# A change to a kernel

A Trainium2 kernel in raw Bass. Each change is traced through the code before it is run; then its result is given, and at the end why.

## The inputs

From the reference program:

~~~python
D_MODEL = 1024
BATCH = 1
SEQ = 256
DEPTH = 2
N_MIXERS = 2
SSM_EXPAND = 2
SSM_D_INNER = SSM_EXPAND * D_MODEL
SSM_HEADDIM = 64
SSM_N_HEADS = SSM_D_INNER // SSM_HEADDIM
SSM_N_GROUPS = 8
SSM_HEADS_PER_GROUP = SSM_N_HEADS // SSM_N_GROUPS
SSM_D_STATE = 128
SSM_CONV_K = 4
SSM_CHUNK = 128
SSM_CONV_DIM = SSM_D_INNER + 2 * SSM_N_GROUPS * SSM_D_STATE
SSM_IN_DIM = SSM_D_INNER + SSM_CONV_DIM + SSM_N_HEADS
ATTN_HEAD_DIM = 64
ATTN_N_HEADS = D_MODEL // (2 * ATTN_HEAD_DIM)
ATTN_V_DIM = 2 * ATTN_HEAD_DIM
ATTN_QKV_DIM = 3 * D_MODEL
ROT_DIM = ATTN_HEAD_DIM // 4
ROPE_THETA = 500000.0
Q_BLOCK = 128
MOE_GROUPS = 4
MOE_EXPERTS_PER_GROUP = 8
MOE_N_EXPERTS = MOE_GROUPS * MOE_EXPERTS_PER_GROUP
MOE_TOP_K = 2
MOE_D_FF = 512
MOE_BLOCK = 128
DEEPNORM_ALPHA = (2 * DEPTH) ** 0.25
DEEPNORM_BETA = (8 * DEPTH) ** -0.25
NORM_EPS = 1e-5
N_SSM_LAYERS = (DEPTH + N_MIXERS - 1) // N_MIXERS
N_ATTN_LAYERS = DEPTH // N_MIXERS
N_META = 16
EXPAND = 2
BLOCK = 128
def setup_inputs(seed=0):
    out = dict(first_inputs(seed))
    for name, value in second_inputs(seed + 1).items():
        if name != "x":
            out[name + "_2"] = value
    return out
def setup_inputs(seed=0):
    import zlib
    import numpy as np
    out = dict(_drawn_inputs(seed))
    spreads = {}
    factors = {'ssm_d': 5.437,
     'ssm_norm_w': 3.256,
     'attn_lam_k2': 3.53,
     'attn_subln_w': 5.825,
     'norm_g_2': 6.636,
     'mla_g_q_lat_2': 8.0,
     'mla_g_kv_lat_2': 8.0,
     'mla_g_qn_2': 8.0,
     'mla_g_kn_2': 8.0,
     'swa_g_qn_2': 8.0,
     'swa_g_kn_2': 8.0,
     'swa_sink_2': 8.0,
     'lru_b_a_2': 64.0,
     'lru_b_x_2': 63.924,
     'lru_conv_b_2': 8.0}
    for name, (base, spread) in spreads.items():
        noise = np.random.default_rng([zlib.crc32(name.encode()), seed]).standard_normal(out[name].shape)
        drawn = base * np.exp(spread * noise) if base else spread * noise
        out[name] = jnp.asarray(drawn.astype(out[name].dtype))
    for name, factor in factors.items():
        out[name] = (out[name] * factor).astype(out[name].dtype)
    return out
~~~

## The kernel

This version passes the check below. Parts that the changes do not touch are left out, as marked.

~~~python
import itertools
import math
from contextlib import ExitStack
import numpy as np
import concourse.bass as bass
from concourse import mybir
ALU = mybir.AluOpType
ACT = mybir.ActivationFunctionType
AXX = mybir.AxisListType.X
F32 = mybir.dt.float32
BF16 = mybir.dt.bfloat16
I32 = mybir.dt.int32
U32 = mybir.dt.uint32
U16 = mybir.dt.uint16
NSLOT = 8
# ... lines 16 to 42 left out
    def __init__(self, sem, keys, after=None):
        self.sem, self.keys, self.raised, self.after = sem, list(keys), 0, after
# ... lines 45 to 49 left out
    def up(self, *key):
        assert self.keys[self.raised] == key, (self.keys[self.raised], key)
        assert not self.after or self.after.raised == len(self.after.keys)
        self.raised += 1
        return self.sem, 1
# ... lines 55 to 59 left out
    def up(self):
        self.n += 1
        return self.sem, 1
class Banks:
    def __init__(self, banks):
        self.banks, self.i, self.gone, self.at = list(banks), 0, {}, {}
    def take(self, key, gone):
        b = self.banks[self.i % len(self.banks)]
        self.i += 1
        before, self.gone[id(b)], self.at[key] = self.gone.get(id(b)), gone, b
        return b, before
# ... lines 71 to 81 left out
        self.gone[id(b)] = gone
# ... lines 83 to 91 left out
def area(t, at, shape):
    n = int(np.prod(shape))
    ap = t[:, at:at + n]
    if len(shape) == 2:
        ap = ap.rearrange("p (a b) -> p a b", a=shape[0])
    elif len(shape) == 3:
        ap = ap.rearrange("p (a b c) -> p a b c", a=shape[0], b=shape[1])
    elif len(shape) == 4:
        ap = ap.rearrange("p (a b c d) -> p a b c d", a=shape[0], b=shape[1], c=shape[2])
    return ap
# ... lines 102 to 110 left out
def build(nc, A, out):
    ctx = ExitStack()
    with ctx:
# ... lines 114 to 119 left out
        def then(before, *ranges):
            return Sig(before.sem, each(*ranges), before)
        ps = [ctx.enter_context(nc.psum_tensor(f"ps{i}", [128, 512], F32)) for i in range(8)]
        ring_t = sb("ring", [128, NSLOT, 4096])
# ... lines 124 to 138 left out
        xT, hm = xl[:, 0:3072].rearrange("p (k t) -> p k t", k=8), xl[:, 3072:4096]
# ... lines 140 to 153 left out
        def kview(k, n, n0=0, w=None):
            return lambda v: v[:, 0:k * n].rearrange("p (k n) -> p k n", k=k)[:, :, n0:n0 + (w or n)]
        def src(w, r0, r1, c0, c1):
            return w[r0:r1, c0:c1].rearrange("(k p) n -> p k n", p=128)
        def project(e, bout, lhs, rhs, ks, start=True, stop=True):
# ... lines 159 to 162 left out
        G8, U8, H8 = range(8), range(8), range(8)
# ... lines 164 to 169 left out
        turned = Sig(sem("turned"), [(s, t, n) for s in ("m0", "f0", "m1") for t in range(2) for n in range(2)])
        xT_in = Sig(sem("xT_in"), turned.keys)
# ... lines 172 to 180 left out
        mm_z, zs_in, cs_in = sig("mm_z", G8), sig("zs_in", G8), sig("cs_in", G8)
        tr_x, mm_cb, xd_in, Bl_in = sig("tr_x", G8), sig("mm_cb", G8), sig("xd_in", G8), sig("Bl_in", G8)
        mm_seg, acT_in, dec_d = sig("mm_seg", range(2)), sig("acT_in", range(1)), sig("dec_d", G8, range(2))
        rows_out, rows_in = sem("rows_out"), [sem("rows_in0"), sem("rows_in1")]
        x_in, first_in = [sem("x_in"), rows_out], [sem("first_in"), small_in]
        dec_e, dec_in = sig("dec_e", G8, range(2)), sig("dec_in", G8)
# ... lines 187 to 197 left out
        listed, tabled = sig("listed", L2, (-1, 0, 1) + tuple(range(2, NE // 2, 2))), then(acum_mm, L2)
# ... lines 199 to 208 left out
        gained = then(conv, L2, ("w", 0, 1))
        tail_in, aside_in = first_in[0], sem("aside_in")
        x_pe, x_dve, x_act, x_dma = sem("x_pe"), sem("x_dve"), sem("x_act"), sem("x_dma")
# ... lines 212 to 221 stand in the diff
        qkT_in = Sig(sem("qkT_in"), qkT_mm.keys)
        sc_mm, sc_max, sc_exp = sig("sc_mm", H8, range(2)), sig("sc_max", H8), sig("sc_exp", H8, range(2))
        p_in, pT_mm, pT_in, av_mm, av_in = (sig(n, H8) for n in ("p_in", "pT_mm", "pT_in", "av_mm", "av_in"))
# ... lines 225 to 227 left out
        spl_abs, spl_ln = then(dt_abs, range(1)), then(dt_ln, range(1))
        ZR = [(0, 2), (0, 0), (0, 1), (1, 2), (1, 0), (1, 1)]
        z_sq, z_var, z_rs = Sig(y_sq.sem, ZR, y_sq), Sig(y_var.sem, ZR, y_var), Sig(sem("z_rs"), ZR)
        mz_in, mzT_in = then(ygT_in, range(1)), then(cs_in, range(1))
        mx_in = then(mzT_in, range(1))
# ... lines 233 to 236 left out
        lat_in, lat_m = then(mz_in, range(2), range(2)), then(off_in, (0, 1))
        kp_in, hm_zero = then(dtA_in, range(1)), then(sl_rs, range(1))
        cleared = then(hm_zero, range(1))
        padded = then(cleared, range(1))
# ... lines 241 to 243 left out
        rz_mm, rz_in = then(mm_S, range(2)), then(sc_max, range(2))
        eg_mm, eg_in = then(rz_mm, range(16)), then(expa_e, range(16))
# ... lines 246 to 249 left out
        pq_m, pk_m, kp_u = then(dte_d, range(4, 8)), then(e_sub, (4,)), sig("kp_u", range(4))
        NR = [(0, 0), (1, 0)] + [x for u in range(1, 8) for x in ([(0, u), (1, u)] if u <= 4 else [(0, u)])]
        nr_sq, nr_var, nr_rs, nr_in = (Sig(sem(n), NR) for n in ("nr_sq", "nr_var", "nr_rs", "nr_in"))
        TU = [(i, u, j) for i, u in NR for j in range(3 if u < 4 else 2)]
# ... lines 254 to 260 stand in the diff
        tp_a = sig("tp_a", U8, range(2), range(3))
        ev_mm, ev_in, mv_in = sig("ev_mm", U8, range(2)), sig("ev_in", U8, range(2)), then(acT_in, range(4))
        EO = [(0, 8, 0, 0), (0, 8, 1, 0), (0, 0, 2, 0)] + [
# ... lines 264 to 266 left out
        eo_in = Sig(sem("eo_in"), [(0, 0), (0, 1), (0, 2), (1, 2), (1, 0), (1, 1)])
        oc_mm, og_mm, lr_mm = then(mm_conv, G8, range(2)), then(mm_z, G8, range(2)), then(tr_x, G8, G8)
        OUT = ((0, 0, 0, 512), (0, 1, 0, 512), (1, 0, 0, 512), (1, 1, 0, 256), (1, 1, 256, 256))
# ... lines 270 to 278 stand in the diff
                self.sems = [sem(f"slot{i}") for i in range(NSLOT)] + [rows_in[0]]
                self.arrived, self.gone, self.chunks = [0] * NSLOT + [16 * 3], [None] * (NSLOT + 1), {}
                self.order = list(range(NSLOT + 1))
            def add(self, key, pieces, gone, slots=NSLOT):
                s = next(x for x in self.order if x < slots)
                self.last(s)
                self.arrived[s] += 16 * pieces
                self.chunks[key] = (s, self.arrived[s], self.gone[s])
                self.gone[s] = gone
# ... lines 288 to 290 left out
            def view(self, *key):
                s = self.chunks[key][0]
                return xl[:, :] if s == NSLOT else ring_t[:, s, :]
# ... lines 294 to 296 left out
            def before(self, *key):
                return self.chunks[key][2]
        ring = Ring()
# ... lines 300 to 305 left out
        ring.add(("sum",), 0, out_mm("p5"))
        WO = [(0, 0, "c21"), (1, 1, "p3"), (0, 1, "p7"), (1, 0, "p4")]
        for hf, n, last in WO:
            ring.add(("wo", hf, n), 1, out_mm(last))
        def ring_moe(l):
            ring.last(NSLOT)
            ring.order.insert(6, ring.order.pop())
            ring.gone[NSLOT] = qkv_mm(1, 2, 1) if l else mm_z(7)
            for p in P16:
                for name, done in (("mg", gate_mm), ("mu", up_mm), ("md", dn_mm)):
                    for a in range(2):
                        if (name, p, a) not in ASIDE:
                            ring.add((name, l, p, a), 2 if (name, p, a) == PARTED or (name, l, p, a) == EARLY else 1,
                                     done(l, p, a), NSLOT + 1)
# ... lines 320 to 330 stand in the diff
        ring.add(("lat", 0), 1, lat_mm(1, 0), E)
        ring.add(("lat", 1), 1, lat_mm(1, 1), E)
        ring.add(("eg", 0), 1, eg_mm(3), E)
# ... lines 334 to 360 left out
        t1, t2 = m(2, 32), m(2, 32)
# ... lines 362 to 383 left out
        mx, mi, s4, mxg, shift = m(2, 8), m(2, 8), m(2, 8), m(2, 8), m(40)
# ... lines 385 to 388 left out
        S = m(2, 2, 128)
# ... lines 390 to 408 left out
        gx, hx, hTx = area(big, 2048, (512,)), area(big, 2560, (512,)), area(big, 3072, (4, 128))
# ... lines 410 to 415 left out
        qs, ks_, vs_ = m(2, 512), m(2, 512), [m(2, 512), m(2, 512)]
        ae = [m(2, 384), m(2, 384)]
        aT, osb = [m(3, 128), m(3, 128)], m(4, 2, 128)
# ... lines 419 to 424 stand in the diff
        s2 = [m(3, 2), m(3, 2)]
        mxn, sm, esk = [m(3), m(3)], [m(3), m(3)], m(3)
        spl, sp2, sp3 = m(32), m(32), m(32)
        zt = [area(work, 4608 + t * 1024, (1024,)) for t in range(3)]
        xTu = [area(work, 4608 + t * 1024, (8, 128)) for t in range(2)]
        zdiag = [area(work, 6656 + t * 128, (128,)) for t in range(2)]
        zjunk = [area(big, 1024 + i * 512, (512,)) for i in range(4)]
# ... lines 432 to 434 left out
        lat, junk = area(work, m.at, (3, 704)), area(work, m.at + 2112, (384,))
# ... lines 436 to 438 left out
        tail = ring_t[:, NSLOT - 2:NSLOT, :].rearrange("p s n -> p (s n)")
# ... lines 440 to 452 left out
        rr, tu, hf = [m(2, 2, 272), m(2, 2, 272)], m(2, 2, 272), m(2, 2, 272)
# ... lines 454 to 459 left out
        def oflat(hf, n, c0=0, c1=3072):
# ... lines 461 to 472 left out
        ab, eb, ob = Banks(ps), Banks(ps), Banks(ps)
# ... lines 474 to 481 left out
        def tensor_in(e, g, part):
# ... lines 483 to 507 left out
            else:
                if j == 0:
                    e.wait_ge(*zs_in(g - 1))
# ... lines 511 to 528 left out
        def tensor_scan(e, g, part):
            i = g % 2
            BT, CT = cs[:, i, 2, :], cs[:, i, 3, :]
            if part == 0:
                e.wait_ge(*cs_in(g))
                if g:
                    e.wait_ge(*yv_in(g - 1))
                    e.wait_ge(*dec_in(g - 1))
# ... lines 537 to 546 left out
            elif part == 1:
                if g == 0:
                    e.wait_ge(consts, 48)
                    e.wait_ge(*dte_d(0))
                    e.wait_ge(*zs_in(0))
                    for t in range(2):
# ... lines 553 to 558 left out
                        last.then_inc(*mm_seg.up(t))
                e.wait_ge(*xd_in(g))
                e.wait_ge(*Bl_in(g))
# ... lines 562 to 564 left out
            elif part == 2:
                e.wait_ge(*dec_in(g))
# ... lines 567 to 582 left out
        def tensor_mix(e, name):
            lhs, rhs = {
# ... lines 585 to 590 left out
            elif name == "p5":
                e.wait_ge(*mix("s1"))
            elif name == "p2":
                e.wait_ge(*ring("wo", 1, 0))
                e.wait_ge(*zs_in(7))
            elif name == "p6":
                e.wait_ge(*mix("t2"))
            elif name == "p3":
                e.wait_ge(*mix("s4"))
            elif name == "p7":
                e.wait_ge(*mix("r12"))
# ... lines 602 to 605 left out
        def tensor_last_group(e, name, t, n):
            if name == "c11":
                e.wait_ge(*ygT_in(7))
            elif name == "c22":
                e.wait_ge(*dec_d(7, 1))
                e.wait_ge(*ring("wo", 1, 1))
            elif name == "c12":
                e.wait_ge(*mix("r22"))
            else:
                e.wait_ge(*mix("c11"))
                e.wait_ge(*mix("t4"))
# ... lines 617 to 620 left out
        def tensor_router(e, l, bank, turn, idle):
# ... lines 622 to 624 left out
            for t in range(2):
                for n in range(2):
                    e.wait_ge(*(gained(l, n) if t else ln_out(s, t, n)))
                    tensor_turn(e, s, t, n, turn[n])
                if t == 0:
                    e.wait_ge(*gained(l, "w"))
                    e.matmul(bank[0][:, 128:168], ones[:, :], wsum, start=True, stop=True)
                for n in range(2):
                    e.wait_ge(*xT_in(s, t, n))
# ... lines 634 to 642 left out
        def tensor_ranks(e, l, bank, counts, idle, spent=None):
# ... lines 644 to 651 left out
            e.matmul(bank[:, 32:64], triS, mk[:, 1, :], start=False, stop=True).then_inc(*rank_mm.up(l, 1))
# ... lines 653 to 709 left out
        def tensor_hidden(e, l, p):
# ... lines 711 to 721 left out
            for name, b, done in (("mg", gate_b, gate_mm), ("mu", up_b, up_mm)):
# ... lines 723 to 730 left out
                for a in range(2):
# ... lines 732 to 745 left out
                    for k in range(4):
                        if (name, p, k) == ("mg", 2, 2):
                            e.wait_ge(*xg1(l, 2 + a))
                        if (name, p, a, k) == ("mg", 1, 0, 2):
                            last.then_inc(*done.up(l, 1, -1))
# ... lines 751 to 753 left out
                    last.then_inc(*done.up(l, p, a))
# ... lines 755 to 841 left out
        X_PE = [(t, what) for t in range(2) for what in ("u", "T", "d0", "d1")]
        X_DVE = [(t, what) for t in range(2) for what in ("x", "h", "hT")] + [(2, "shift"), (2, "back")]
        X_ACT = [(t,) for t in range(2)]
# ... lines 845 to 901 left out
        def scalar_crowded(e, l, i, x):
            xp, xd, xa = Sig(x_pe, X_PE), Sig(x_dve, X_DVE), Sig(x_act, X_ACT)
            for t in range(2):
# ... lines 905 to 907 left out
                e.activation(gx, ps[0][:, :], ACT.Silu).then_inc(*xa.up(t))
        def vector_crowded(e, l, i, x):
            xp, xd, xa = Sig(x_pe, X_PE), Sig(x_dve, X_DVE), Sig(x_act, X_ACT)
            for t in range(2):
                e.wait_ge(*xa(t))
# ... lines 913 to 928 left out
        def tensor_qkv(e, hg, w, t, ks=range(8)):
            if t == 0 and ks[0] == 0:
                e.wait_ge(*ring("qkv", hg, w))
            if ks[0] == 0:
                b, gone = ab.take(("qkv", hg, w, t), qkv_in(hg, w, t))
                if gone:
                    e.wait_ge(*gone)
            wv = kview(8, 512)(ring.view("qkv", hg, w))
            last = project(e, ab["qkv", hg, w, t][:, :], lambda k: xT[:, k, t * 128:(t + 1) * 128],
# ... lines 938 to 943 stand in the diff
            for hp in range(2):
                b, gone = ab.take(("qkT", hg, w, hp), qkT_in(hg, w, hp))
                if gone:
# ... lines 947 to 952 left out
        def tensor_scores(e, hd):
            hg, hh = hd // 4, hd % 4
            bb = []
            for c in range(2):
                b, gone = ab.take(("sc", hd, c), sc_exp(hd, c))
# ... lines 958 to 980 left out
        def tensor_values(e, hd):
# ... lines 982 to 986 left out
            e.wait_ge(*qkv_in(hg, 2, 1))
# ... lines 988 to 1000 left out
        def tensor_attn_out(e, half, t, n, hps=(0, 1)):
# ... lines 1002 to 1006 left out
            if t + n == 0 and hps[0] == 0:
                e.wait_ge(*ring("ao", half))
            wv = kview(4, 1024)(ring.view("ao", half))[:, :, n * 512:(n + 1) * 512]
# ... lines 1010 to 1016 left out
        def tensor_attention(e):
            for t in range(2):
                if t == 0:
                    tensor_warm(e, row_b[0], 12)
                for n in range(2):
# ... lines 1022 to 1038 stand in the diff
            tensor_scores(e, 0)
            tensor_scores(e, 1)
            tensor_qkv(e, 1, 0, 0)
# ... lines 1042 to 1077 left out
        def meta_proj(e, b, lhs, rhs, ks, cols, start=True, stop=True):
# ... lines 1079 to 1132 left out
        def tensor_rows(e, name, u, wv, cols, evict, evict_m, done):
            for t in range(3):
# ... lines 1135 to 1141 left out
                last.then_inc(*done.up(u, t))
# ... lines 1143 to 1242 left out
        def tensor_even_scores(e, u, j):
# ... lines 1244 to 1248 left out
            for t in range(2):
# ... lines 1250 to 1254 left out
                e.matmul(b[:, far], identb, swm[:, t, far], start=False, stop=True,
                         skip_group_check=True).then_inc(*es_mm.up(u, j, t))
# ... lines 1257 to 1314 left out
        def tensor_even_out(e, n, k0, t, part=None, between=0):
# ... lines 1316 to 1328 left out
            first, final = k0 == 0 and ks[0] == 0, k0 == 8 and ks[-1] == 7
# ... lines 1330 to 1452 left out
        def tensor_odd_first(e, name, c0, c1):
            e.wait_ge(*ring("ow", 0))
            wv = kview(8, 512)(ring.view("ow", 0))
            done, gone_in, skip = (oc_mm, oc_in, 0) if name == "oc" else (og_mm, og_in, 16)
# ... lines 1457 to 1497 left out
        def tensor_odd_mix(e, name):
            lhs, rhs = {
                "p1": (yo(0, 0), oo(0, 0)), "p5": (ysum2, None), "p2": (yo(0, 1), oo(1, 0)), "p6": (yo(0, 0), oo(0, 0)),
                "p3": (yo(0, 1), oo(1, 1)), "p7": (yo(1, 0), oo(0, 1)), "p4": (yo(1, 1), oo(1, 0))}[name]
            first = name in ("p1", "p5", "p2", "p4")
# ... lines 1503 to 1506 left out
            if name == "p1":
                e.wait_ge(*ring("oo", 0, 0))
                e.wait_ge(*y_in(5))
            elif name == "p5":
                e.wait_ge(*odd_mix("s1"))
            elif name == "p2":
                e.wait_ge(*ring("oo", 1, 0))
            elif name == "p6":
                e.wait_ge(*odd_mix("t2"))
            elif name == "p3":
                e.wait_ge(*odd_mix("s4"))
            elif name == "p7":
                e.wait_ge(*odd_mix("r12"))
            elif name == "p4":
                e.wait_ge(*odd_mix("t4"))
            for k in range(6):
                w = rhs[:, k, :] if rhs is not None else wsum2[k // 4][:, k % 4 * 512:k % 4 * 512 + 512]
                last = e.matmul(eb["oo", OB[name]][:, :], lhs[:, k, :], w, start=first and k == 0, stop=k == 5,
                                skip_group_check=True)
# ... lines 1526 to 1540 left out
        def tensor_odd(e):
# ... lines 1542 to 1556 left out
            e.wait_ge(*y_in(6))
            tensor_odd_late(e, (12, 13))
            e.wait_ge(*y_in(7))
# ... lines 1560 to 1572 left out
                        tensor_mix(e, ("p1", "p5", "p2", "p6")[part])
# ... lines 1574 to 1600 left out
        def scalar_turned(e, s, t, n, bank):
            e.wait_ge(*turned(s, t, n))
            e.copy((xR if s[0] == "m" else xT)[:, 4 * n:4 * n + 4, t * 128:(t + 1) * 128],
                   bank[:, :].rearrange("p (k t) -> p k t", k=4)).then_inc(*xT_in.up(s, t, n))
# ... lines 1605 to 1611 left out
        def scalar_z(e, g):
# ... lines 1613 to 1615 left out
            e.activation(zs[:, g % 2].rearrange("p t n -> p (t n)"), ps[7][:, :], ACT.Silu).then_inc(*zs_in.up(g))
# ... lines 1617 to 1619 left out
        def scalar_mamba(e):
# ... lines 1621 to 1624 left out
            e.activation(t1, t1, ACT.Exp, scale=-1.0).then_inc(*as_.up())
            e.wait_ge(*as_())
            e.activation(t2, t1, ACT.Ln, bias=1.0).then_inc(*dt_ln.up(0))
            e.wait_ge(*mm_z(0))
            e.activation(zs[:, 0, 0], ps[7][:, 0:256], ACT.Silu).then_inc(*as_.up())
            e.activation(zs[:, 0, 1], ps[5][:, 0:256], ACT.Silu).then_inc(*zs_in.up(0))
# ... lines 1631 to 1635 left out
            for g in range(8):
# ... lines 1637 to 1639 left out
                e.copy(Bl, ps[1][:, 0:128]).then_inc(*Bl_in.up(g))
                for t in range(2):
                    e.wait_ge(*dec_d(g, t))
# ... lines 1643 to 1652 left out
                e.copy(S0, ps[6][:, 0:256]).then_inc(*S0_in.up(g))
# ... lines 1654 to 1670 left out
        def scalar_mixed(e, l, turn):
# ... lines 1672 to 1682 left out
            e.activation(s4[:, :, 4], s4[:, :, 3], ACT.Exp).then_inc(*e_exp.up(l))
# ... lines 1684 to 1694 left out
        def scalar_moe(e, l):
            e.wait_ge(*ln_out(f"m{l}", 1, 1))
            e.copy(hb[:, 0], h[:, 0:2, :]).then_inc(*hb1_in.up(l))
            scalar_gathered(e, l, 0)
            for p in P16:
# ... lines 1700 to 1706 left out
                e.copy(hT, th_b[:, :].rearrange("p (f s) -> p f s", f=4)).then_inc(*hT_in.up(l, p))
# ... lines 1708 to 1723 left out
                if p == 0:
                    e.wait_ge(*rest_in(l))
                    e.copy(hb[:, 1], rest).then_inc(*hb2_in.up(l))
# ... lines 1727 to 1729 left out
                if p == 2:
                    scalar_gathered(e, l, 4)
            crowded(e, l, scalar_crowded, x_act, X_ACT, x_go_act, v)
# ... lines 1733 to 1738 stand in the diff
                e.copy((qT, kT)[w][hg][:, 2 * hp:2 * hp + 2, :],
                       ab["qkT", hg, w, hp][:, :].rearrange("p (j t) -> p j t", j=2)).then_inc(*qkT_in.up(hg, w, hp))
        HALF = (slice(0, 128), slice(128, 384))
        def scalar_scores(e, hd):
            i = hd % 2
            e.wait_ge(*sc_max(hd))
            for c in range(2):
                b = ab["sc", hd, c]
# ... lines 1747 to 1750 left out
        def scalar_turned_p(e, hd):
            e.wait_ge(*pT_mm(hd))
            e.copy(aT[hd % 2], ab["pT", hd][:, 0:384].rearrange("p (a b) -> p a b", a=3)).then_inc(*pT_in.up(hd))
        def scalar_values(e, hd):
            b = ab["av", hd]
            e.wait_ge(*av_mm(hd))
            e.copy(osb[:, hd % 4], b[:, 0:256].rearrange("p (t e) -> p t e", t=2)).then_inc(*as_.up())
# ... lines 1758 to 1760 left out
        def scalar_subln(e, hg, hp):
            e.wait_ge(*oT_mm(hg, hp))
            at = 4 * hg + 2 * hp
            e.activation(oT[:, at:at + 2, :], ab["oT", hg, hp][:, :].rearrange("p (h t) -> p h t", h=2),
                         ACT.Copy, scale=C("subln")).then_inc(*oT_in.up(hg, hp))
# ... lines 1766 to 1772 stand in the diff
            load_ln(e, 2)
            e.wait_ge(*ang_in(0))
# ... lines 1775 to 1786 stand in the diff
            scalar_scores(e, 0)
            scalar_scores(e, 1)
            scalar_qkv(e, 1, 0, 0)
# ... lines 1790 to 1822 left out
        def scalar_proj_q(e, u, rows=(0, 1, 2)):
            for t in rows[0:3 if u == 0 else 2]:
                e.wait_ge(*pq_mm(u, t))
                b = eb["pq", u, t]
                if u < 4:
                    e.copy(UQ[:, t, :, :], b[:, 0:384].rearrange("p (j d) -> p j d", j=2)).then_inc(*pq_in.up(u, t))
                else:
                    e.copy(UQ[:, t, :, 0:128], two(b, 0)).then_inc(*pq_in.up(u, t))
        def scalar_proj_kv(e, u):
            for t in range(2 if u else 3):
# ... lines 1833 to 1835 left out
                e.copy(UK[:, t, :, 0:128], kv4[:, :, 0:128] if u < 4 else two(b, 0)).then_inc(*as_.up())
                e.copy(VM if t == 2 else vb[u % 2][:, t, :, :], kv4[:, :, 128:256] if u < 4 else two(b, 256)).then_inc(*pk_in.up(u, t))
# ... lines 1838 to 1850 left out
        def scalar_turned_unit(e, i, u):
            N, RR, M = ((QN, QR, QM), (KN, KR, KM))[i]
            n = 256 if 0 < u < 4 else 272
            for j in range(3 if u < 4 else 2):
                e.wait_ge(*tu_mm(i, u, j))
                b, to = eb["tu", i, u, j], N[u % 2][:, j, :] if j < 2 else RR[u % 2]
                if u == 0:
                    e.copy(M[:, j, :, :], b[:, 256:384].rearrange("p (u t) -> p u t", u=4)[:, :, 0:16]).then_inc(*as_.up())
                if i and j == 1 and 0 < u < 4:
                    e.wait_ge(*tu_in(1, 0, 2))
                    e.copy(N[u % 2][:, :, 256:272], M[:, 0:2, u, :]).then_inc(*as_.up())
                if i and j == 2 and 0 < u:
                    e.copy(RR[u % 2][:, 256:272], M[:, 2, u, :]).then_inc(*as_.up())
                e.copy(to[:, 0:n], b[:, 0:n]).then_inc(*tu_in.up(i, u, j))
# ... lines 1865 to 1873 left out
        def scalar_even_turned_p(e, u, j):
            for kt in range(3):
                r, nk = (mrows(j), 16) if kt == 2 else (slice(0, 128), 128)
                e.wait_ge(*tp_mm(u, j, kt))
                e.copy(pt[j][r, kt, :], eb["tp", u, j, kt][0:nk, 0:272]).then_inc(*tp_a.up(u, j, kt))
# ... lines 1879 to 1889 left out
        def scalar_even(e):
            e.copy(xT[:, :, 256:272], mzT[:, :, :]).then_inc(*mx_in.up(0))
# ... lines 1892 to 1974 left out
        def scalar_odd_gate(e, cb):
            if cb > 1:
                e.wait_ge(*y_in(cb - 2))
            for j in range(2):
                e.wait_ge(*og_mm(cb, j))
                e.activation(sgt[cb % 2][:, j, 16:272], eb["og", cb, j][:, 0:256], ACT.Silu).then_inc(*og_in.up(cb, j))
        def scalar_root(e, cb):
            e.wait_ge(*sq_in(cb))
            e.activation(tt[cb % 2], tt[cb % 2], ACT.Sqrt).then_inc(*rt_in.up(cb))
        def scalar_odd(e):
            scalar_odd_gate(e, 0)
            for cb in range(8):
                i = cb % 2
                if cb > 1:
                    e.wait_ge(*b_in(cb - 2))
                for x, (ki, j, r) in enumerate(each(range(2), range(2), range(2))):
                    e.wait_ge(*lr_mm(cb, x))
                    e.activation((rr, ii)[ki][i][:, j, r, 16 * r:272], eb["lr", cb, x][:, 16 * r:272], ACT.Sigmoid,
                                 bias=C(("ba", "bx")[ki], 16 * r + 2 * cb + j)).then_inc(*lr_in.up(cb, x))
                e.wait_ge(*lr_in(cb, 3))
                if cb > 1:
                    e.wait_ge(*y_in(cb - 2))
                for dst, scale, done in ((tt[i], spl, lt_in), (aa[i], sp3, la_in)):
                    for j, r in each(range(2), range(2)):
# ... lines 1999 to 2001 left out
                        a.then_inc(*(done.up(cb) if j and r else as_.up()))
# ... lines 2003 to 2038 left out
            e.tensor_tensor(ya(1, 0), ya(0, 0), ya(1, 0), ALU.subtract).then_inc(*mix.up("s3"))
            e.wait_ge(x_in[0], 48)
            e.wait_ge(*out_mm("p1"))
            e.scalar_tensor_tensor(out=hpart(0, 0), in0=hpart(0, 0), scalar=ALPHA, in1=oacc["p1"][:, :], op0=ALU.mult,
                                   op1=ALU.add).then_inc(*mix.up("r11"))
            e.wait_ge(*mix("s3"))
            e.tensor_tensor(ya(0, 0), ysum, ya(0, 0), ALU.subtract).then_inc(*mix.up("s2"))
            e.wait_ge(*mix("t3"))
            e.tensor_tensor(wflat(0, 0), wflat(0, 1), wflat(0, 0), ALU.add).then_inc(*mix.up("t2"))
            e.wait_ge(*out_mm("p5"))
            e.scalar_tensor_tensor(out=hpart(1, 1), in0=hpart(1, 1), scalar=ALPHA, in1=oacc["p5"][:, :], op0=ALU.mult,
                                   op1=ALU.add).then_inc(*mix.up("r22"))
# ... lines 2051 to 2053 left out
            e.tensor_tensor(ya(0, 1), ya(0, 1), ya(0, 0), ALU.subtract).then_inc(*mix.up("s4"))
            e.wait_ge(*mix("t2"))
            e.tensor_tensor(wflat(1, 0), wflat(1, 0), wflat(0, 0), ALU.subtract).then_inc(*mix.up("t4"))
        def vector_mixed_rows(e):
            def add(name, done, t, n, before):
                e.wait_ge(*out_mm(done))
                e.wait_ge(*mix(before))
                e.tensor_tensor(hpart(t, n), hpart(t, n), oacc[done][:, :], ALU.add).then_inc(*mix.up(name))
# ... lines 2062 to 2132 left out
                    e.tensor_tensor(wsumv, wflat(0, 1), wflat(0, 0), ALU.subtract).then_inc(*mix.up("t1"))
# ... lines 2134 to 2136 left out
                    e.tensor_tensor(wflat(0, 1), wflat(1, 1), wflat(0, 1), ALU.subtract).then_inc(*mix.up("t3"))
# ... lines 2138 to 2140 left out
                    e.tensor_tensor(ysum, ya(1, 0), ya(1, 1), ALU.add).then_inc(*mix.up("s1"))
# ... lines 2142 to 2206 left out
        def vector_ln_gain(e, s, t):
            e.wait_ge(ln_in, 16 * {"m0": 1, "f0": 3, "m1": 4, "f1": 6}[s])
            for n, c_ in enumerate((slice(0, 512), slice(512, 1024))):
                e.scalar_tensor_tensor(out=h[:, t, c_], in0=macc[t][n][:, :] if s[0] == "f" else h[:, t, c_],
                                       scalar=mv[:, t, 0:1], in1=lnb[:, 0, c_],
                                       op0=ALU.subtract, op1=ALU.mult).then_inc(*vs.up())
# ... lines 2213 to 2222 left out
        def vector_ln_mixed(e, l, acc, done):
# ... lines 2224 to 2227 left out
            e.tensor_reduce(wsum, w8.rearrange("p k n -> p n k"), AXX, ALU.add).then_inc(*gained.up(l, "w"))
# ... lines 2229 to 2237 left out
            for n in range(2):
                c_ = slice(512 * n, 512 * n + 512)
                e.scalar_tensor_tensor(out=h[:, 1, c_], in0=h[:, 1, c_], scalar=mv[:, 1, 0:1], in1=lnb[:, 0, c_],
                                       op0=ALU.subtract, op1=ALU.mult).then_inc(*gained.up(l, n))
# ... lines 2242 to 2246 left out
        def vector_route(e, l, bank):
            iota, ingroup = R("iota")[:, 0:32], R("ingroup")
            for t in range(2):
# ... lines 2250 to 2252 left out
                if t == 0:
                    e.tensor_copy(shift, bank[0][:, 128:168]).then_inc(*vs.up())
# ... lines 2255 to 2277 left out
                if t == 0:
                    e.tensor_scalar(gl[:, 0, 0:4], lg[:, 0:4], mxg[:, 0, 0:1], None, ALU.subtract).then_inc(*vs.up())
        def vector_subs(e, l):
            e.tensor_scalar(gl[:, 1, 0:4], gl[:, 1, 0:4], mxg[:, 1, 0:1], None, ALU.subtract).then_inc(*g_sub.up(l))
            e.tensor_tensor(s4[:, :, 3], mx[:, :, 1], mx[:, :, 0], ALU.subtract).then_inc(*e_sub.up(l))
        def vector_gates(e, l):
            e.wait_ge(*g_exp(l))
            e.tensor_reduce(s4[:, :, 1], gl[:, :, 0:4], AXX, ALU.add).then_inc(*vs.up())
# ... lines 2286 to 2290 left out
            e.reciprocal(s4[:, :, 6], s4[:, :, 5]).then_inc(*vs.up())
            e.wait_ge(*vs())
            e.tensor_tensor(s4[:, :, 7], s4[:, :, 6], s4[:, :, 4], ALU.mult).then_inc(*vs.up())
            e.tensor_tensor(wg, wg, bc(s4[:, :, 6], 2, 32), ALU.mult).then_inc(*vs.up())
            e.wait_ge(*vs())
            e.tensor_tensor(oh, oh, bc(s4[:, :, 7], 2, 32), ALU.mult).then_inc(*vs.up())
# ... lines 2297 to 2299 left out
        def vector_rank(e, l, t):
# ... lines 2301 to 2303 left out
            e.tensor_scalar(rk[:, t, :], rk[:, t, :], 1.0, None, ALU.subtract).then_inc(*ranked.up(l, t))
# ... lines 2305 to 2314 left out
        def vector_table(e, l):
# ... lines 2316 to 2324 left out
            e.tensor_tensor(tmp, wg, tab[:, :, :, 1], ALU.subtract).then_inc(*vs.up())
# ... lines 2326 to 2328 left out
            e.tensor_tensor(tab[:, :, :, 3], tmp, tab[:, :, :, 2], ALU.subtract).then_inc(*tabled.up(l))
# ... lines 2330 to 2337 left out
        def vector_rows(e, l, p, n):
# ... lines 2339 to 2347 left out
            e.scalar_tensor_tensor(out=hs, in0=row_b[n][:, :], scalar=wsl[:, p % 2:p % 2 + 1], in1=ypart(0, n),
                                   op0=ALU.mult, op1=ALU.subtract).then_inc(*vs.up())
# ... lines 2350 to 2352 left out
            e.tensor_tensor(ypart(2, n), hs, ypart(1, n), ALU.subtract).then_inc(*(ys1 if n else ys0).up(l, p))
# ... lines 2354 to 2357 left out
        def vector_moe(e, l):
# ... lines 2359 to 2378 left out
            for p in P16:
# ... lines 2380 to 2409 left out
                if p == 0:
                    e.wait_ge(*hb1_in(l))
                    e.wait_ge(*dn_mm(l, 0, 1))
                    e.tensor_tensor(rest, h[:, 0:2, :], hb[:, 0], ALU.subtract).then_inc(*rest_in.up(l))
                    e.wait_ge(*hb2_in(l))
                    e.wait_ge(*rest_in(l))
                    e.tensor_tensor(hb[:, 2], rest, hb[:, 1], ALU.subtract).then_inc(*hb3_in.up(l))
# ... lines 2417 to 2423 left out
        def vector_wrap(e, i):
# ... lines 2425 to 2428 left out
            e.tensor_scalar(a2, a2, MG, None, ALU.subtract).then_inc(*vs.up())
# ... lines 2430 to 2433 left out
            e.tensor_scalar(ang, ang, PI, -PI, ALU.min, ALU.max).then_inc(*ang_in.up(i))
        def vector_rope(e, hg, w):
            v4 = (qs, ks_)[w].rearrange("p t (c d) -> p t c d", c=8)
# ... lines 2437 to 2443 stand in the diff
            e.tensor_tensor(u[0], r1, cb_, ALU.mult).then_inc(*vs.up())
            e.tensor_tensor(u[1], r2, sb_, ALU.mult).then_inc(*vs.up())
            e.tensor_tensor(u[2], r2, cb_, ALU.mult).then_inc(*vs.up())
            e.tensor_tensor(u[3], r1, sb_, ALU.mult).then_inc(*vs.up())
# ... lines 2448 to 2453 stand in the diff
        def vector_largest_score(e, hd):
            i = hd % 2
            for c in range(2):
                b = ab["sc", hd, c]
# ... lines 2458 to 2462 left out
        def vector_shares(e, hd):
# ... lines 2464 to 2469 left out
            for t in range(2):
                p0, p1 = ae[i][:, 0, HALF[t]], ae[i][:, 1, HALF[t]]
                e.tensor_scalar(p0, p0, sums[i][:, 0, t:t + 1], None, ALU.mult).then_inc(*vs.up())
                e.wait_ge(*vs())
                a = e.scalar_tensor_tensor(out=p0, in0=p1, scalar=sums[i][:, 1, t:t + 1], in1=p0, op0=ALU.mult, op1=ALU.add)
                a.then_inc(*(p_in.up(hd) if t else vs.up()))
        def vector_attention(e):
            for t in range(2):
                vector_ln_sum(e, "f0", t, lambda t, n: last_mm(0, n, t))
            e.wait_ge(late, 64)
            e.tensor_tensor(lp[:, 0:1], C("lamv", 0), C("lamv", 1), ALU.mult).then_inc(*vs.up())
            e.tensor_tensor(lp[:, 1:2], C("lamv", 2), C("lamv", 3), ALU.mult).then_inc(*lp_in.up(0))
            e.tensor_copy(pf, posi[:, :]).then_inc(*vs.up())
            e.wait_ge(*vs())
# ... lines 2484 to 2497 stand in the diff
                vector_scores(e, hd)
            vector_scores(e, 2)
            vector_rope(e, 1, 0)
# ... lines 2501 to 2526 left out
        def vector_meta_sum(e, x, dst, parts, done):
            for j, part in enumerate(parts):
# ... lines 2529 to 2534 left out
                a.then_inc(*(done if done and j == 3 else vs.up()))
# ... lines 2536 to 2557 left out
        def vector_latent_var(e, t):
            e.wait_ge(*l_sq(t))
            e.tensor_scalar(s2[0][:, t, :], s2[0][:, t, :], EPS2, None, ALU.add).then_inc(*l_var.up(t))
        def vector_latent(e, t):
# ... lines 2562 to 2566 left out
            for u in (range(4) if t == 2 else range(1)):
                r, to = (slice(0, 16), mrows(u)) if t == 2 else (slice(0, 128), slice(0, 128))
                e.tensor_copy(kp[to, t, :], lat[r, t, 640:704]).then_inc(*(kp_in.up(0) if t == 1 else vs.up()))
# ... lines 2570 to 2572 left out
        def vector_norm(e, i, u, between=()):
# ... lines 2574 to 2605 left out
            e.tensor_tensor(x1, v[0], v[1], ALU.subtract).then_inc(*vs.up())
# ... lines 2607 to 2659 left out
        def vector_even(e):
            def done(t, n):
# ... lines 2662 to 2794 left out
        def vector_odd_part(e, name, done, t, n, c=0):
# ... lines 2796 to 2800 left out
            e.tensor_tensor(ysum2, yo(1, 0), yo(1, 1), ALU.add).then_inc(*odd_mix.up("s1"))
            e.wait_ge(*odd_mix("s1"))
            e.tensor_tensor(yo(1, 0), yo(0, 0), yo(1, 0), ALU.subtract).then_inc(*odd_mix.up("s3"))
            vector_odd_part(e, "r11", "p1", 0, 0)
            e.wait_ge(*odd_mix("s3"))
            e.tensor_tensor(yo(0, 0), ysum2, yo(0, 0), ALU.subtract).then_inc(*odd_mix.up("s2"))
            e.wait_ge(*odd_mix("t3"))
            e.tensor_tensor(oflat(0, 0), oflat(0, 1), oflat(0, 0), ALU.add).then_inc(*odd_mix.up("t2"))
# ... lines 2809 to 2812 left out
            e.tensor_tensor(yo(0, 1), yo(0, 1), yo(0, 0), ALU.subtract).then_inc(*odd_mix.up("s4"))
            e.wait_ge(*odd_mix("t2"))
            e.tensor_tensor(oflat(1, 0), oflat(1, 0), oflat(0, 0), ALU.subtract).then_inc(*odd_mix.up("t4"))
# ... lines 2816 to 2827 left out
                    e.tensor_tensor(wsum2[1], oflat(0, 1, 2048), oflat(0, 0, 2048), ALU.subtract).then_inc(*odd_mix.up("t1"))
# ... lines 2829 to 2831 left out
                    e.tensor_tensor(oflat(0, 1), oflat(1, 1), oflat(0, 1), ALU.subtract).then_inc(*odd_mix.up("t3"))
# ... lines 2833 to 2926 left out
        def sync_aside(e, w, gone, halves=(0, 1)):
# ... lines 2928 to 3158 left out
    I = {k: np.asarray(v) for k, v in inputs.items()}
# ... lines 3160 to 3170 left out
~~~

## The check

Each version is built for the chip and then run in the instruction-level simulator with its race detector on. The run must end, and the outputs must be finite and agree with the reference within bounds. A version can fail by a data race, a semaphore race, a deadlock, NaN or inf, wrong values, a read of memory that it has not written, or a refusal by the build. The simulator fills memory that was never written with NaN and refuses most reads of bytes that still belong to an earlier tile.

## Change 1, to the kernel above

~~~diff
--- before.py
+++ after.py
@@ -212,10 +212,13 @@
         x_arrived, x_go_pe, x_go_act, x_go_sp = sem("x_arrived"), sem("x_go_pe"), sem("x_go_act"), sem("x_go_sp")
         ang_in, trig = sig("ang_in", range(2)), sig("trig", range(2))
         lp_in, lam_mm, lam_e = (sig(n, range(1)) for n in ("lp_in", "lam_mm", "lam_e"))
-        QKV = [(0, w, t) for t in range(2) for w in range(3)] + [(1, 2, 0)] + [
+        QKV = [(0, 2, 0), (0, 2, 1), (1, 2, 0)] + [
             (1, w, t) for w in range(2) for t in range(2)] + [(1, 2, 1)]
         QKV_LOADS = [(0, 0), (0, 1), (0, 2), (1, 2), (1, 0), (1, 1)]
         qkv_mm, qkv_in = Sig(sem("qkv_mm"), QKV), Sig(sem("qkv_in"), QKV)
+        qk_mm = then(mm_seg, ("p1", "p2", "p5", "p6", "p3", "p7", "p4"))
+        qk_copied = then(zs_in, ("r11", "r22", "r12", "r21"))
+        qk_mix = then(xd_in, ("t1", "t3", "s1", "s3", "s2", "s4", "t2", "t4", "c11", "c12", "c22", "c21"))
         roped = sig("roped", range(2), range(2))
         TQK = [(0, 0), (0, 1), (1, 0), (1, 1)]
         qkT_mm = Sig(sem("qkT_mm"), [k + (i,) for k in TQK for i in range(2)])
@@ -254,7 +257,7 @@
         tu_mm, tu_in = Sig(sem("tu_mm"), TU), Sig(sem("tu_in"), TU)
         PAIRED = ((0, 0), (1, 0), (0, 1), (1, 1))
         es_mm = Sig(mm_seg.sem, [(u, *x) for u in range(4) for x in PAIRED + ((0, 2),)] + [
-            (u, j, t) for u in range(4, 8) for j in range(2) for t in range(2 if j else 3)], mm_seg)
+            (u, j, t) for u in range(4, 8) for j in range(2) for t in range(2 if j else 3)], qk_mm)
         es_exp = then(nega_e, U8, range(2), range(3))
         es_max, sk_exp, ep_in = sig("es_max", U8, range(2)), sig("sk_exp", range(4, 8), range(2)), sig("ep_in", U8, range(2))
         tp_mm = sig("tp_mm", U8, range(2), range(3))
@@ -270,9 +273,9 @@
         SEVEN = ("p1", "p5", "p2", "p6", "p3", "p7", "p4")
         oo_mm = Sig(mm_cb.sem, [(x,) for x in SEVEN] + [x[0:3] for x in OUT], mm_cb)
         odd_mix = then(mix, ("t1a", "t1", "t3", "s1", "s3", "r11", "s2", "t2", "r22", "s4", "t4", "r12", "r21", "r2b"))
-        oc_in, sq_in, b_in, y_in = then(gained, G8, range(2)), then(xd_in, G8), then(dec_d, G8), then(dec_in, G8)
+        oc_in, sq_in, b_in, y_in = then(gained, G8, range(2)), then(qk_mix, G8), then(dec_d, G8), then(dec_in, G8)
         oo_in = Sig(yv_in.sem, [x[0:3] for x in OUT], yv_in)
-        og_in, lr_in, lt_in = then(zs_in, G8, range(2)), then(mx_in, G8, G8), then(Bl_in, G8)
+        og_in, lr_in, lt_in = then(qk_copied, G8, range(2)), then(mx_in, G8, G8), then(Bl_in, G8)
         la_in, rt_in, ix_in = then(dec_e, G8), then(S0_in, G8), then(y_rs, G8)
         class Ring:
             def __init__(self):
@@ -320,11 +323,13 @@
         ring_moe(0)
         assert ring.before(*PARTED[:1], 0, *PARTED[1:]) == gate_mm(0, 1, 0)
         for hg, w in QKV_LOADS:
-            ring.add(("qkv", hg, w), 1, qkv_mm(hg, w, 1), NSLOT - 1)
+            ring.add(("qkv", hg, w), 1, qkv_mm(hg, w, 1) if hg or w == 2 else qk_mm("p7" if w else "p4"), NSLOT - 1)
+        ring.add(("qksum",), 0, qk_mm("p7"), NSLOT - 1)
         ring.add(("ao", 0), 1, ao_mm(0, 1, 1), NSLOT - 1)
         ring.add(("ao", 1), 1, ao_mm(1, 1, 1), NSLOT - 1)
         ring.gone[NSLOT - 1] = sc_mm(7, 1)
-        for x in (NSLOT - 1, ring.chunks["ao", 0][0], ring.chunks["ao", 1][0]):
+        for x in [ring.chunks["qkv", 1, w][0] for w in (2, 0, 1)] + [
+                NSLOT - 1, ring.chunks["ao", 0][0], ring.chunks["ao", 1][0]]:
             ring.last(x)
         ring_moe(1)
         E = NSLOT - 2
@@ -419,6 +424,12 @@
         oT = area(big, 0, (8, 256))
         qT = [area(big, 2048, (4, 256)), area(big, 3072, (4, 256))]
         kT = [area(ring_t[:, NSLOT - 1, :], i * 1024, (4, 256)) for i in range(2)]
+        xsum = [area(ring.view("qksum"), 512 * i, (4, 128)) for i in range(4)]
+        qksum = area(ring.view("qksum"), 2048, (4, 512))
+        def xa(t, hf):
+            return xT[:, 4 * hf:4 * hf + 4, t * 128:(t + 1) * 128]
+        def wqk(hf, n):
+            return kview(8, 512)(ring.view("qkv", 0, n))[:, 4 * hf:4 * hf + 4, :]
         m = Arena(small, 704)
         m(32)
         zss, zrs = m(3, 2), m(4)
@@ -938,6 +949,37 @@
                            lambda k: wv[:, k, :], ks, start=ks[0] == 0, stop=ks[-1] == 7)
             if ks[-1] == 7:
                 last.then_inc(*qkv_mm.up(hg, w, t))
+        def tensor_qk_mix(e, name):
+            lhs, rhs = {
+                "p1": (xa(0, 0), wqk(0, 0)), "p2": (xa(0, 1), wqk(1, 0)), "p5": (xsum[0], qksum), "p6": (xsum[1], wqk(0, 0)),
+                "p3": (xsum[3], wqk(1, 1)), "p7": (xsum[2], wqk(0, 1)), "p4": (xa(1, 1), wqk(1, 0))}[name]
+            bank = {"p1": "a", "p6": "a", "p7": "a", "p5": "f", "p3": "f", "p2": "c", "p4": "e"}[name]
+            first = name in ("p1", "p2", "p5", "p4")
+            if first:
+                last_read = {"a": "c22", "f": "c12", "c": "c11", "e": "c21"}
+                b, gone = ab.take(("qk", bank), qk_mix(last_read[bank]))
+                if gone:
+                    e.wait_ge(*gone)
+            if name == "p1":
+                e.wait_ge(*ring("qkv", 0, 0))
+                e.wait_ge(*xT_in("f0", 0, 0))
+            elif name == "p2":
+                e.wait_ge(*xT_in("f0", 0, 1))
+            elif name == "p5":
+                e.wait_ge(*qk_mix("s1"))
+            elif name == "p6":
+                e.wait_ge(*qk_mix("t2"))
+                e.wait_ge(*qk_copied("r11"))
+            elif name == "p3":
+                e.wait_ge(*qk_copied("r22"))
+            elif name == "p7":
+                e.wait_ge(*qk_copied("r12"))
+            elif name == "p4":
+                e.wait_ge(*qk_mix("t4"))
+            for k in range(4):
+                last = e.matmul(ab["qk", bank][:, :], lhs[:, k, :], rhs[:, k, :], start=first and k == 0, stop=k == 3,
+                                skip_group_check=True)
+            last.then_inc(*qk_mm.up(name))
         def tensor_turn_qk(e, hg, w):
             s = (qs, ks_)[w]
             e.wait_ge(*roped(hg, w))
@@ -1022,17 +1064,16 @@
                     e.wait_ge(*ln_out("f0", t, n))
                     tensor_turn(e, "f0", t, n, ps[4 * t + n])
                 if t == 0:
-                    for n in range(2):
-                        e.wait_ge(*xT_in("f0", 0, n))
-                        tensor_qkv(e, 0, 0, 0, range(4 * n, 4 * n + 4))
-            tensor_qkv(e, 0, 1, 0)
+                    tensor_qk_mix(e, "p1")
+                    tensor_qk_mix(e, "p2")
             tensor_qkv(e, 0, 2, 0)
             e.wait_ge(*lp_in(0))
             e.matmul(ps[7][:, 0:2], ones[:, :], lp, start=True, stop=True).then_inc(*lam_mm.up(0))
             ab.gone[id(ps[7])] = lam_e(0)
             e.wait_ge(*xT_in("f0", 1, 1))
-            for w in range(3):
-                tensor_qkv(e, 0, w, 1)
+            for name in ("p5", "p6", "p3", "p7", "p4"):
+                tensor_qk_mix(e, name)
+            tensor_qkv(e, 0, 2, 1)
             tensor_qkv(e, 1, 2, 0)
             tensor_turn_qk(e, 0, 0)
             tensor_turn_qk(e, 0, 1)
@@ -1733,6 +1774,9 @@
         def scalar_qkv(e, hg, w, t):
             e.wait_ge(*qkv_mm(hg, w, t))
             e.copy((qs, ks_, vs_[hg])[w][:, t, :], ab["qkv", hg, w, t][:, :]).then_inc(*qkv_in.up(hg, w, t))
+        def scalar_qk_copy(e, name, done, bank, to):
+            e.wait_ge(*qk_mm(done))
+            e.copy(to, ab["qk", bank][:, :]).then_inc(*qk_copied.up(name))
         def scalar_turned_qk(e, hg, w):
             for hp in range(2):
                 e.wait_ge(*qkT_mm(hg, w, hp))
@@ -1766,7 +1810,7 @@
         def scalar_attention(e):
             for n in range(2):
                 scalar_turned(e, "f0", 0, n, ps[n])
-            scalar_qkv(e, 0, 0, 0)
+            scalar_qk_copy(e, "r11", "p1", "a", qs[:, 0, :])
             for n in range(2):
                 scalar_turned(e, "f0", 1, n, ps[4 + n])
             e.wait_ge(*ln_out("f0", 1, 1))
@@ -1775,12 +1819,13 @@
             e.activation(sinT, ang, ACT.Sin).then_inc(*trig.up(0))
             e.wait_ge(*ang_in(1))
             e.activation(cosT, ang, ACT.Sin).then_inc(*trig.up(1))
-            scalar_qkv(e, 0, 1, 0)
             scalar_qkv(e, 0, 2, 0)
             e.wait_ge(*lam_mm(0))
             e.activation(lam[:, 0:2], ps[7][:, 0:2], ACT.Exp).then_inc(*lam_e.up(0))
-            for w in range(3):
-                scalar_qkv(e, 0, w, 1)
+            scalar_qk_copy(e, "r22", "p5", "f", ks_[:, 1, :])
+            scalar_qk_copy(e, "r12", "p6", "a", ks_[:, 0, :])
+            scalar_qk_copy(e, "r21", "p7", "a", qs[:, 1, :])
+            scalar_qkv(e, 0, 2, 1)
             scalar_qkv(e, 1, 2, 0)
             scalar_turned_qk(e, 0, 0)
             scalar_turned_qk(e, 0, 1)
@@ -2437,7 +2482,10 @@
             r1, r2 = v4[:, :, :, 0:8], v4[:, :, :, 8:16]
             cb_, sb_ = bc(cosT, 2, 8), bc(sinT, 2, 8)
             u = [x.rearrange("p t (c d) -> p t c d", c=8) for x in u4]
-            e.wait_ge(*qkv_in(hg, w, 1))
+            if hg:
+                e.wait_ge(*qkv_in(hg, w, 1))
+            else:
+                e.wait_ge(*qk_mix("c22" if w else "c21"))
             e.wait_ge(*trig(1))
             if hg or w:
                 e.wait_ge(*(roped(hg, 0) if w else roped(0, 1)))
@@ -2448,6 +2496,30 @@
             e.wait_ge(*vs())
             e.tensor_tensor(r1, u[0], u[1], ALU.subtract).then_inc(*vs.up())
             e.tensor_tensor(r2, u[2], u[3], ALU.add).then_inc(*roped.up(hg, w))
+        def vector_qk_weights(e):
+            e.wait_ge(*ring.before("qksum"))
+            e.wait_ge(*ring("qkv", 0, 0))
+            e.wait_ge(*ring("qkv", 0, 1))
+            e.tensor_tensor(qksum, wqk(0, 1), wqk(0, 0), ALU.subtract).then_inc(*qk_mix.up("t1"))
+            e.wait_ge(*qk_mix("t1"))
+            e.tensor_tensor(wqk(0, 1), wqk(1, 1), wqk(0, 1), ALU.subtract).then_inc(*qk_mix.up("t3"))
+        def vector_qk_rows(e):
+            e.wait_ge(*xT_in("f0", 1, 1))
+            e.tensor_tensor(xsum[0], xa(1, 0), xa(1, 1), ALU.add).then_inc(*qk_mix.up("s1"))
+            e.tensor_tensor(xsum[2], xa(0, 0), xa(1, 0), ALU.subtract).then_inc(*qk_mix.up("s3"))
+            e.wait_ge(*qk_mix("s1"))
+            e.tensor_tensor(xsum[1], xsum[0], xa(0, 0), ALU.subtract).then_inc(*qk_mix.up("s2"))
+            e.wait_ge(*qk_mix("s2"))
+            e.tensor_tensor(xsum[3], xa(0, 1), xsum[1], ALU.subtract).then_inc(*qk_mix.up("s4"))
+            e.wait_ge(*qk_mm("p1"))
+            e.tensor_tensor(wqk(0, 0), wqk(0, 1), wqk(0, 0), ALU.add).then_inc(*qk_mix.up("t2"))
+            e.wait_ge(*qk_mm("p2"))
+            e.wait_ge(*qk_mix("t2"))
+            e.tensor_tensor(wqk(1, 0), wqk(1, 0), wqk(0, 0), ALU.subtract).then_inc(*qk_mix.up("t4"))
+        def vector_qk_add(e, name, done, copied, bank, x):
+            e.wait_ge(*qk_mm(done))
+            e.wait_ge(*qk_copied(copied))
+            e.tensor_tensor(x, x, ab["qk", bank][:, :], ALU.add).then_inc(*qk_mix.up(name))
         def vector_scores(e, hd):
             vector_largest_score(e, hd)
             vector_shares(e, hd)
@@ -2484,14 +2556,20 @@
             e.tensor_tensor(ang, bc(pf, 2, 8), bc(R("inv"), 1, 2), ALU.mult).then_inc(*vs.up())
             e.wait_ge(*vs())
             vector_wrap(e, 0)
+            vector_qk_weights(e)
             e.wait_ge(*trig(0))
             e.tensor_scalar(ang, ang, math.pi / 2, None, ALU.add).then_inc(*vs.up())
             e.wait_ge(*vs())
             vector_wrap(e, 1)
+            vector_qk_rows(e)
+            vector_qk_add(e, "c11", "p2", "r11", "c", qs[:, 0, :])
             e.wait_ge(*lam_e(0))
             e.tensor_tensor(lam[:, 2:3], lam[:, 1:2], lam[:, 0:1], ALU.subtract).then_inc(*vs.up())
             e.wait_ge(*vs())
             e.tensor_scalar(lam[:, 2:3], lam[:, 2:3], LI, None, ALU.subtract).then_inc(*vs.up())
+            vector_qk_add(e, "c12", "p3", "r12", "f", ks_[:, 0, :])
+            vector_qk_add(e, "c22", "p7", "r21", "a", ks_[:, 1, :])
+            vector_qk_add(e, "c21", "p4", "r21", "e", qs[:, 1, :])
             vector_rope(e, 0, 0)
             vector_rope(e, 0, 1)
             for hd in (0, 1):
~~~

### Trace

1. Hunks in order.
 - Signals: `QKV` drops q and k of head group 0. New chains are `qk_mm` on `mm_seg`'s semaphore, `qk_copied` on `zs_in`'s and `qk_mix` on `xd_in`'s. `es_mm`, `og_in` and `sq_in` move behind them.
 - Ring: new `gone` values for `("qkv",0,0)` and `("qkv",0,1)`, a load-free chunk `("qksum",)`, and three more `ring.last` calls.
 - Views: `xsum`, `qksum`, `xa`, `wqk`.
 - Tensor: `tensor_qk_mix` and a new order in `tensor_attention`.
 - Scalar: `scalar_qk_copy` with r11, r22, r12, r21.
 - Vector: `vector_rope` wait changed; `vector_qk_weights`, `vector_qk_rows` and four `vector_qk_add` calls.

2. Is the algebra right? Take A = `xa(t, hf)` and B = `wqk(hf, n)`.
 - t1 gives B12-B11 in `qksum`. t3 overwrites `wqk(0,1)` with B22-B12. t2 gives B22-B12+B11 in `wqk(0,0)`. t4 gives B21-T2 in `wqk(1,0)`, the negated T4.
 - s1 = A21+A22, s3 = A11-A21, s2 = s1-A11, s4 = A12-s2.
 - Products: p1 A11·B11, p2 A12·B21, p5 s1·t1, p6 s2·t2, p3 s4·B22, p7 s3·t3, p4 A22·t4.
 - Bank a holds p1, then p1+p6, then p1+p6+p7. Bank f holds p5, then p5+p3.
 - `qs[:,0]` = p1+p2 is C11. `ks_[:,0]` = (p1+p6)+(p5+p3) is C12. `ks_[:,1]` = p5+(p1+p6+p7) is C22. `qs[:,1]` = (p1+p6+p7)+p4 is C21, with the sign carried by t4. The four results are the Winograd ones.

3. Do raise orders match the keys that `up` asserts?
 - Tensor: p1, p2, then p5, p6, p3, p7, p4, equal to `qk_mm`.
 - Scalar: r11, r22, r12, r21, equal.
 - Vector: t1, t3, s1, s3, s2, s4, t2, t4, c11, c12, c22, c21, equal.
 - `QKV`: (0,2,0), (0,2,1), (1,2,0), then the group 1 keys, as tensor and scalar call them.
 - Longer chains such as `mzT_in` then `mx_in` already exist, so a third link is an existing form.

4. Which banks do the takes give? If `ab` starts at index 0: a is ps0, c is ps1, v(0,2,0) is ps2, f is ps3, e is ps4, v(0,2,1) is ps5, v(1,2,0) is ps6. That is five takes where the old code also used five before (0,2,1)'s successor, so `ps[7]` for lambda stays free and guarded by `lam_e(0)`. The transposes of t=0 used ps0 and ps1. p1 waits `xT_in("f0",0,0)` and p2 waits `xT_in("f0",0,1)`, so their scalar readers are finished. Transposes of t=1 use ps4 and ps5, and `xT_in("f0",1,1)` is waited before p5. `ab` is built as `Banks(ps)`, whose `gone` starts empty.

5. Can accumulation across groups break? The Trainium skill's PSUM page says a start clears the bits of its whole bank, so an interleaved start in ps0 or ps3 would spoil p6, p7 or p3. Between p1 and p7 the starts go to ps1, ps4, ps5, ps2, ps7 and ps3. Between p5 and p3 only p6 runs, in ps0 without start. Neither sum is cleared.

6. Do two engines meet in a bank? p6 waits `qk_copied("r11")`, and p7 waits `qk_copied("r12")`, both scalar reads of a. p3 waits r22 in f. Vector reads a in c22 after r21 and p7. It reads f in c12 after p3 and r12, a count that includes r22. Bank e is written by p4 and read only by c21; c by p2 and c11. Each addition has one PSUM input. The next taker of ps0 gets `qk_mix("c22")`, the last reader of a.

7. SBUF hazards in the weights. t3 waits t1 before overwriting `wqk(0,1)`. t2 overwrites `wqk(0,0)` after `qk_mm("p1")`; its input from t3 was covered when `qk_mix("s1")`, a higher count, was waited. t4 waits p2 and t2. p3 reads `wqk(1,1)` without its own ring wait, yet vector waited `ring("qkv",0,1)` and tensor waits vector's later s1 and t2. p5 needs t1, and s1 stands above it. p3 needs s4, and p6's wait on t2 includes it. p7 needs s3 and t3, also below t2.

8. Does slot reuse hold? Six loads and `qksum` fill the seven slots below 7: call them s0 to s6. `ao 0` takes s0 behind p4, whose product is the last on `wqk(1,0)`; p6 is earlier. `ao 1` takes s1 behind p7, after p3 read `wqk(1,1)`. s6 is released by p7, the last reader of `xsum` (p5, p6, p3, p7) and `qksum` (p5). Extents are 4·512 plus 2048, exactly 4096. The first write to s6 waits `ring.before("qksum")`, the last reader of that slot's ring chunk in the first mixture layer.

9. The order entering `ring_moe(1)` becomes s2, s6, s3, s4, s5, 7, 8, s0, s1, where before it was s1, s2, s3, s4, s5, 7, 8, s6, s0. Could a later fixed slot break? `tail` names slots 6 and 7, and its first writer stands in left-out lines. Chunk waits themselves come from `gone` and follow the permutation. Nothing printed fixes a physical number to a reader.

10. Is there a cycle?
 - Vector's `vector_qk_weights` needs only DMA loads, then `trig(0)`. Scalar reaches that after r11 (p1 needs only load and xT) and the t=1 transposes.
 - Vector's rows need xT, p1 and p2, all issued before any vector-dependent product. c11 needs p2 and r11. Then it waits `lam_e(0)`: tensor does v(0,2,0) and the lambda product, scalar has `ang_in(1)` from before the rows.
 - p5 and p6 follow s1 and t2; r22 then r12 follow; p3 and p7 follow those; r21, c12, c22, p4 and c21 finish. No engine waits on its own later instruction.

11. Removed waits. `vector_rope` lost `qkv_in(0,w,1)`. For w=0 it waits c21, the last count of `qk_mix`; this covers c11 and, through vector's waits, r11 and r21. For w=1 c22 covers c12 and r22. `qs` is rewritten for group 1 after `scalar_turned_qk(0,·)`, as before. Any use of the removed `qkv_mm(0,0,·)` keys would be in unprinted lines; the printed users are (1,2,1) and `(hg,2,1)`.

12. Is it legal and accurate? Vector works on SBUF operands plus one PSUM input, moving width is 512, and stationary tiles are 128 by 128. The combinations add one or two fp32 additions per operand, so rounding growth is small, though a second router follows.

13. Weighing: no fault follows from the printed lines. The riskiest access is t2's overwrite of `wqk(0,0)`, closed by `e.wait_ge(*qk_mm("p1"))`, with the release of the `qksum` slot next, closed by `qk_mm("p7")`. What remains is the permuted slots against unseen fixed buffers, and unseen uses of removed keys. The forecast is a pass.

Verdict before the run: it passes the check (chance of passing: 84 in 100).

### Result

The version passed the check.

## Why change 1 passed

A near version failed with a data race:

~~~text
PsumBankConflict: PSUM bank conflict (core 0): DVE READ(ps0) and the earlier Activation READ(ps0) both use PSUM bank 0, partitions 0-31, and nothing orders them: the earlier instruction is Activation instruction #206 and engine DVE is only synchronized with Activation instructions through #205.
Prior Instruction I-11677 : ACT TensorCopy wait:S[mm_seg]>=8 out=[dt.float32@work_set+512:[[7680, 128], [1, 512]]] in=[dt.float32@ps0_set:[[512, 128], [1, 512]]]  update:S[zs_in]++1
[cut]
~~~

From that version to this one:

~~~diff
--- before.py
+++ after.py
@@ -2569,5 +2569,5 @@
             e.tensor_scalar(lam[:, 2:3], lam[:, 2:3], LI, None, ALU.subtract).then_inc(*vs.up())
             vector_qk_add(e, "c12", "p3", "r12", "f", ks_[:, 0, :])
-            vector_qk_add(e, "c22", "p7", "r22", "a", ks_[:, 1, :])
+            vector_qk_add(e, "c22", "p7", "r21", "a", ks_[:, 1, :])
             vector_qk_add(e, "c21", "p4", "r21", "e", qs[:, 1, :])
             vector_rope(e, 0, 0)
~~~

Bank a, which is ps0, is read by two engines after p7: Scalar copies it with `scalar_qk_copy(e, "r21", "p7", "a", qs[:, 1, :])` and Vector adds it into `ks_[:, 1, :]`. Both become ready once `qk_mm("p7")` is met. The Trainium skill's page "PSUM — Partial Sum Buffer" counts read against read by two engines in one bank and quadrant as a collision, so that wait alone orders nothing between them.

The line that orders them is `vector_qk_add(e, "c22", "p7", "r21", "a", ks_[:, 1, :])`, through `e.wait_ge(*qk_copied(copied))`.

The near version passed "r22" there. r22 comes second in `qk_copied`, before r12 and r21. Vector had already waited for r12 in c12, so it was synchronized only up to the copy before r21. The message names exactly this: the Scalar copy waits `mm_seg` >= 8, which is two `mm_seg` keys plus the sixth product, p7; it raises `zs_in` and is one instruction past the last one Vector knows. For the data r22 was enough, since it supplies p5 in `ks_[:, 1, :]`; only the bank needed r21. c21 reads bank e and waits r21 for `qs[:, 1, :]`. The rule is in the skill page and the message.

On a chip. No chip run of this version is shown, and a pass in the simulator leaves that open.

The trace in hindsight. The forecast was right. Step 6 decided it: "Vector reads a in c22 after r21 and p7" is the order the near version lacked, though step 13 ranked t2's overwrite as riskiest.

False: step 4, "five takes where the old code also used five before (0,2,1)'s successor"; each has six before (1,2,0), seven with it, and ps7 still stays free. Step 11, "the printed users are (1,2,1) and (hg,2,1)"; `qkv_mm(hg, w, 1)` and `qkv_in(hg, w, 1)` also stand, for group 1. Step 12, "one or two fp32 additions per operand"; s4 and t4 each take three. Step 9, "Nothing printed fixes a physical number to a reader"; `kT` is a fixed view of slot `NSLOT - 1`, guarded by `ring.gone[NSLOT - 1] = sc_mm(7, 1)`, and that slot keeps its place in the order. Step 10, "needs only DMA loads"; `vector_qk_weights` first waits `ring.before("qksum")`, which step 8 itself names as the last reader of that slot's ring chunk in the first mixture layer.

Steps 9 and 11 rested on left-out lines: `tail`'s writers, unseen key users. The pass settles these doubts for the simulator only.

To carry over. When two engines read one PSUM bank and quadrant after the same matmul, check that what the later reader has waited for covers the earlier read, as r21 does here; a wait that suffices for the SBUF data may stop one copy too early for the bank.
